# Layer block with feed-forward, S5 state-space and gated linear attention

A Trainium2 kernel in Tile, and a series of changes to it. Each change is traced through the code, then its result is given.

The kernel runs a normalised feed-forward stage, an S5 state-space branch, gated linear attention and an output merge over 1056 to 1072 columns cut into three chunks. `Weights` loads raw tiles on the sync queue and splits each into high and low parts, and `group` sums three products per k-slice on TensorE in PSUM. `Sched` steps Python generators once per matmul group, so the S5 pieces `tables`, `states` and `outputs` are written between the main matmuls. S5 data changes its partition layout by passing through the DRAM tiles `ub`, `kd` and `yb`. Tile derives the semaphore waits from tracked reads and writes, and a tile gets its slot only after the earlier tile in that slot has had its last access.

## The kernel

This version passes the check below. Parts that the changes do not touch are left out, as marked.

~~~python
from contextlib import ExitStack
import numpy as np
import concourse.bass as bass
from concourse import mybir
from concourse.masks import make_identity
P = 128
FT, FR, I32 = mybir.dt.float32, mybir.dt.float32r, mybir.dt.int32
AF, OP = mybir.ActivationFunctionType, mybir.AluOpType
EPS = 1e-6
GATE_TAU = 16.0
QSCALE = 128 ** -0.5
MAGIC = 12582912.0
TWO_PI_HI = 6.28125
TWO_PI_LO = 0.0019353071795864769
class Ops:
    def __init__(self, nc):
        self.nc = nc
    def tt(self, out, a, b, op, eng=None):
        (eng or self.nc.vector).tensor_tensor(out=out, in0=a, in1=b, op=op)
    def mul(self, out, a, b, eng=None):
        self.tt(out, a, b, OP.mult, eng)
    def add(self, out, a, b, eng=None):
        self.tt(out, a, b, OP.add, eng)
    def sub(self, out, a, b, eng=None):
        self.tt(out, a, b, OP.subtract, eng)
    def ts(self, out, a, s1, op0, s2=None, op1=None, eng=None):
        kw = {} if op1 is None else dict(op1=op1)
        (eng or self.nc.vector).tensor_scalar(out=out, in0=a, scalar1=s1, scalar2=s2, op0=op0, **kw)
    def stt(self, out, a, s, b, op0, op1):
        self.nc.vector.scalar_tensor_tensor(out=out, in0=a, scalar=s, in1=b, op0=op0, op1=op1)
    def cmul(self, ore, oim, ar, ai, br, bi, t1, t2, engs=None):
        e1, e2 = engs or (None, None)
        self.mul(t1, ar, br, e1)
        self.mul(t2, ai, bi, e2)
        self.mul(ore, ar, bi, e1)
        self.mul(oim, ai, br, e2)
        self.add(oim, ore, oim, e2)
        self.sub(ore, t1, t2, e1)
# ... lines 39 to 114 left out
def s5_powers(o, apr, api, L, br):
    (t1, t2) = L
    n = 1
    while n < 8:
        h = min(n, 8 - n)
        o.cmul(apr[:, n + 1:n + 1 + h], api[:, n + 1:n + 1 + h],
               apr[:, 1:1 + h], api[:, 1:1 + h],
               br(apr[:, n:n + 1], h), br(api[:, n:n + 1], h), t1[:, :h], t2[:, :h])
        n += h
        yield
class S5:
    NT = 146
    def __init__(self, ctx, tc, nc, A, ps_sm, par, ident, dram):
        self.tc, self.nc, self.A, self.ps_sm = tc, nc, A, ps_sm
        self.par, self.ident, self.dram = par, ident, dram
        self.o = Ops(nc)
        self.bp = ctx.enter_context(tc.tile_pool(name="s5base", bufs=1))
        b = self.bp
        self.apr = b.tile([P, 9, 32], FT, name="apr")
        self.api = b.tile([P, 9, 32], FT, name="api")
        self.cf = [b.tile([P, 32], FT, name=f"cf{i}") for i in range(2)]
        self.r8 = b.tile([P, 32], FT, name="r8")
        self.wp = [b.tile([P, 8, 32], FT, name=f"wp{i}") for i in range(2)]
        self.delta = b.tile([P, 16], FT, name="delta")
        self.pg = b.tile([64, 129], FT, name="pg")
        nc.sync.dma_start(self.pg, A["par2"])
        self.Ad = [dram.tile([8, 64, 64], FT, name=f"Ad{i}") for i in range(2)]
        self.kd = [dram.tile([P, 8, 16], FT, name=f"kd{i}") for i in range(8)]
        self.ub = [dram.tile([P, 8, self.NT], FT, name=f"ub{i}") for i in range(8)]
        self.yb = [dram.tile([P, 8, 138], FT, name=f"yb{i}") for i in range(8)]
    def base(self):
# ... lines 146 to 151 left out
        with self.tc.tile_pool(name="s5t", bufs=1) as tp:
            T = lambda n: tp.tile([P, 32], FT, name="a" + n)
# ... lines 154 to 161 left out
            L = [tp.tile([P, 4, 32], FT, name=f"L{i}") for i in range(2)]
# ... lines 163 to 190 left out
        with self.tc.tile_pool(name="s5t2", bufs=1) as tp:
            pg = self.pg
            def T2(n):
                one = n in ("dt",) or (n[0] == "d" and n != "den")
                return tp.tile([64, 1 if one else 64], FT, name="b" + n)
            d = yield from s5_base(o, nc, T2, pg[:, 0:64], pg[:, 64:128], pg[:, 128:129], [64, 64])
            pr = [tp.tile([64, 9, 64], FT, name=f"pr{i}") for i in range(2)]
            o.ts(pr[0][:, 1], d["Er"], 1.0, OP.add)
            nc.vector.tensor_copy(pr[1][:, 1], d["Ei"])
            L = [tp.tile([64, 4, 64], FT, name=f"LL{i}") for i in range(2)]
            yield from s5_powers(o, pr[0], pr[1], L, lambda a, h: a.to_broadcast([64, h, 64]))
            yield
            cp = [tp.tile([64, 8, 64], FT, name=f"cp{i}") for i in range(2)]
            crb, cib = (d[n][:, None, :].to_broadcast([64, 4, 64]) for n in ("cr", "ci"))
            nc.vector.tensor_copy(cp[0][:, 0], d["cr"])
            nc.vector.tensor_copy(cp[1][:, 0], d["ci"])
            for l in (1, 4):
                r = slice(l, l + 4)
                o.cmul(cp[0][:, r], cp[1][:, r], pr[0][:, r], pr[1][:, r], crb, cib, L[0], L[1])
                yield
            for i in range(2):
                for l in range(8):
                    nc.sync.dma_start(self.Ad[i][7 - l], cp[i][:, l])
            yield
    def open_u(self, ctx, pool):
        self.up = pool(ctx, "s5u")
        self.u_done = set()
        self.ust = [self.up.tile([P, 8, self.NT], FT, name=n, bufs=2 if n == "U" else 1) for n in ("U", "ust")]
        for t in self.ust:
            self.nc.gpsimd.memset(t[:, 4:8, 0:8], 0.0)
            self.nc.gpsimd.memset(t[:, 0:4, 138:146], 0.0)
    def open_pools(self, ctx, pool):
        self.tp = pool(ctx, "s5tab", bufs=2)
        self.wk = b = pool(ctx, "s5wk")
        nc, A = self.nc, self.A
        self.h0 = b.tile([P, 64, 8], FT, name="h0")
        self.xs = [b.tile([P, 32, 8], FT, name=f"xs{i}") for i in range(2)]
        self.fin = b.tile([P, 64], FT, name="fin")
        self.blk = [b.tile([P, 4, 32], FT, name=f"blk{i}") for i in range(2)]
        nc.sync.dma_start(self.h0, A["s5h0"])
        for t in self.blk:
            nc.gpsimd.memset(t, 0.0)
        self.toep = [self.wk.tile([P, 8, P], FT, name=f"toep{i}") for i in range(2)]
        for t in self.toep:
            nc.gpsimd.memset(t, 0.0)
    def put_u(self, k, t0, n, ps, last):
        nc = self.nc
        st = self.ust[min(k, 1)]
        npr = min(1024, t0 + n) - t0
        c0 = 10 + t0 // 8
        nc.scalar.activation(out=st[:, :, c0:c0 + npr // 8],
                             in_=ps[:, 0:npr].rearrange("p (n s) -> p s n", s=8), func=AF.Copy)
        if last:
            smp = ps[:, npr:npr + 32].rearrange("p (n s) -> p s n", s=4)
            nc.scalar.activation(out=st[:, 0:4, 0:8], in_=smp, func=AF.Copy)
            nc.scalar.activation(out=st[:, 4:8, 138:146], in_=smp, func=AF.Copy)
            nc.scalar.activation(out=st[:, :, 8:10],
                                 in_=ps[:, npr + 32:npr + 48].rearrange("p (n s) -> p s n", s=8), func=AF.Copy)
            nc.scalar.dma_start(self.ub[k], st)
            self.u_done.add(k)
    def tables(self, k):
        nc, o, A, tp = self.nc, self.o, self.A, self.tp
        js = slice(4 * k, 4 * k + 4)
        v, g = nc.vector, nc.gpsimd
        at = [tp.tile([P, 512], FT, name=f"at{i}", bufs=1) for i in range(2)]
        bt = [tp.tile([P, 512], FT, name=f"bt{i}", bufs=1) for i in range(2)]
        for i in range(2):
            nc.sync.dma_start(at[i], self.Ad[i][:, 8 * k:8 * k + 8, :].rearrange("s g p -> s (g p)")[None, :, :]
                              .to_broadcast([16, 8, 512]))
            nc.sync.dma_start(bt[i], A[("s5bT_re", "s5bT_im")[i]][:, 512 * k:512 * k + 512][:, None, :]
                              .to_broadcast([16, 8, 512]))
        cb = [tp.tile([P, 4, 16], FT, name=f"cb{i}", bufs=1) for i in range(4)]
        for t, n in zip(cb, ("s5c_re", "s5c_im", "s5b_re", "s5b_im")):
            nc.sync.dma_start(t, A[n][:, js])
        yield
        ca = [tp.tile([P, 4, 9, 16], FT, name=f"ca{i}", bufs=1) for i in range(2)]
        t = [tp.tile([P, 4, 9, 16], FT, name=f"ct{i}", bufs=1) for i in range(2)]
        sh = [P, 4, 9, 16]
        cr, ci = (cb[i][:, :, None, :].to_broadcast(sh) for i in range(2))
        ar, ai = (x[:, :, js].rearrange("p l j -> p j l")[:, :, :, None].to_broadcast(sh) for x in (self.apr, self.api))
        o.mul(t[0], cr, ar)
        o.mul(t[1], ci, ai)
        o.mul(ca[1], ci, ar, g)
        yield
        o.sub(ca[0], t[0], t[1])
        o.mul(t[0], cr, ai)
        o.add(ca[1], ca[1], t[0])
        u = [tp.tile([P, 4, 16], FT, name=f"bu{i}", bufs=1) for i in range(4)]
        fr, fi = (self.cf[i][:, js, None].to_broadcast([P, 4, 16]) for i in range(2))
        br, bi = cb[2:]
        o.mul(u[0], fr, br)
        o.mul(u[1], fi, bi)
        o.mul(u[2], fr, bi)
        o.mul(u[3], fi, br)
        for h in range(2):
            r = slice(64 * h, 64 * h + 64)
            o.sub(self.blk[0][r, :, 16 * h:16 * h + 16], u[0][r], u[1][r])
            o.stt(self.blk[1][r, :, 16 * h:16 * h + 16], u[2][r], -1.0, u[3][r], OP.mult, OP.subtract)
        yield
        pk = self.ps_sm()
        for i in range(2):
            for j in range(4):
                nc.tensor.matmul(pk[32 * j:32 * j + 32, :P], self.blk[i][:, j], ca[i][:, j, 0:8].rearrange("p l c -> p (l c)"),
                                 start=(i == 0), stop=(i == 1))
        cx = tp.tile([P, 8, P], FT, name="cx")
        cxv = cx.rearrange("p (j h) x -> p h j x", h=2)
        for h in range(2):
            r = slice(64 * h, 64 * h + 64)
            src = [ca[i][r, :, 1:9].rearrange("p j l c -> p j (l c)") for i in range(2)]
            nc.scalar.activation(out=cxv[0:64, h], in_=src[0], func=AF.Copy)
            nc.scalar.activation(out=cxv[64:128, h], in_=src[1], func=AF.Copy, scale=-1.0)
        yield
        kl = tp.tile([P, 8, 16], FT, name="kl", bufs=1)
        nc.scalar.activation(out=kl.rearrange("p l c -> p (l c)"), in_=pk[:, :P], func=AF.Copy)
        o.stt(kl[:, 0], self.delta, self.par[:, 44 + k:45 + k], kl[:, 0], OP.mult, OP.add)
        nc.sync.dma_start(self.kd[k], kl)
        rot = [tp.tile([P, 4, 130], FT, name=f"rot{i}") for i in range(2)]
        nc.gpsimd.memset(rot[0][:, :, 0:1], 1.0)
        nc.gpsimd.memset(rot[1][:, :, 0:1], 0.0)
        q = [tp.tile([P, 4, 9, 16], FT, name=f"ct{i}", bufs=1).rearrange("p a b c -> p (a b c)")[:, :256]
             .rearrange("p (j n) -> p j n", j=4) for i in range(2)]
        for i in range(8):
            n = 1 << i
            m = min(n, 130 - n)
            wr, wi = (self.wp[c][:, i, js, None].to_broadcast([P, 4, m]) for c in range(2))
            o.cmul(rot[0][:, :, n:n + m], rot[1][:, :, n:n + m], rot[0][:, :, 0:m], rot[1][:, :, 0:m], wr, wi,
                   q[0][:, :, :m], q[1][:, :, :m], engs=(g, g))
            if i == 5:
                yield
                toep = self.toep[k % 2]
                kdv = self.kd[k].rearrange("(g c) l x -> c g (l x)", c=16)
                for s in range(8):
                    nc.sync.dma_start(toep[s::8, :, 16 * s:], kdv[:, :, 0:128 - 16 * s])
        yield
        bx = tp.tile([P, 8, 2, 64], FT, name="bx", bufs=1)
        bv = [bx[:, :, i, :] for i in range(2)]
        V = lambda a: a.rearrange("p (g q) -> p g q", q=64)
        for i in range(2):
            x = [tp.tile([P, 4, 9, 16], FT, name=f"ct{c}", bufs=1).rearrange("p a b c -> p (a b c)")[:, :512] for c in range(2)]
            o.mul(x[0], at[0], bt[i])
            o.mul(x[1], at[1], bt[1 - i], g)
            (o.sub, o.add)[i](bv[i], V(x[0]), V(x[1]))
            if i == 0:
                yield
        self.tab = getattr(self, "tab", {})
        self.tab[k] = (cx, bx, toep, rot)
    def loadu(self, k):
        assert k in self.u_done
        U = self.up.tile([P, 8, self.NT], FT, name="U", bufs=2)
        self.nc.sync.dma_start(U, self.ub[k].rearrange("(g c) s n -> (c s) g n", c=16))
        self.U = getattr(self, "U", {})
        self.U[k] = U
    def states(self, k):
        nc, o, wk = self.nc, self.o, self.wk
        js = slice(4 * k, 4 * k + 4)
        v, g = nc.vector, nc.gpsimd
        cx, bx, toep, rot = self.tab.pop(k)
        U = self.U.pop(k)
        X = [wk.tile([P, 4, 138], FT, name=f"X{i}") for i in range(2)]
        d0 = wk.tile([P, 4, 130], FT, name="d0")
        nc.scalar.activation(out=d0, in_=self.r8[:, js, None].to_broadcast([P, 4, 130]), func=AF.Copy)
        nc.gpsimd.memset(d0[:, :, 0:1], 0.0)
        for b in range(4):
            px = self.ps_sm()
            for h in range(2):
                nc.tensor.matmul(px[:, h * 138:h * 138 + 138], bx[:, 2 * b + h].rearrange("p i q -> p (i q)"),
                                 U[:, 2 * b + h, 8:146], start=True, stop=True)
            for h in range(2):
                for i in range(2):
                    dst, src = X[i][64 * h:64 * h + 64, b], px[64 * i:64 * i + 64, h * 138:h * 138 + 138]
                    if h == 0 or i == 0:
                        nc.scalar.activation(out=dst, in_=src, func=AF.Copy)
                    else:
                        v.tensor_copy(dst, src)
        yield
        xr, xi = X[0][:, :, 0:130], X[1][:, :, 0:130]
        for i in range(2):
            g.tensor_copy(self.xs[i][:, js], X[i][:, :, 130:138])
        t = [wk.tile([P, 4, 130], FT, name=f"st{i}") for i in range(4)]
        o.mul(t[1], rot[1], xi, g)
        o.mul(t[0], rot[0], xr)
        o.mul(t[3], rot[1], xr, g)
        o.mul(t[2], rot[0], xi)
        yield
        G, S = (t[0], t[2]), (t[1], t[3])
        o.add(G[0], t[0], t[1])
        o.sub(G[1], t[2], t[3])
        F = lambda a: a.rearrange("p j n -> p (j n)")
        for i in range(2):
            v.tensor_tensor_scan(F(S[i]), F(d0), F(G[i]), 0.0, OP.mult, OP.add)
        yield
        HT = wk.tile([P, 8, 139], FT, name="HT", bufs=2)
        g.tensor_copy(HT[:, :, 0:8], self.h0[:, 8 * k:8 * k + 8])
        g.memset(HT[:, :, 8:9], 0.0)
        z = (xr, t[0], xi, t[2])
        o.mul(z[1], rot[1], S[1], g)
        o.mul(z[0], rot[0], S[0])
        o.mul(z[3], rot[0], S[1], g)
        o.mul(z[2], rot[1], S[0])
        HV = HT.rearrange("p (j h) n -> p h j n", h=2)
        yield
        for h in range(2):
            r = slice(64 * h, 64 * h + 64)
            o.sub(HV[0:64, h, :, 9:139], z[0][r], z[1][r])
            o.add(HV[64:128, h, :, 9:139], z[2][r], z[3][r])
        g.tensor_copy(self.fin[:, 8 * k:8 * k + 8, None], HT[:, :, 138:139])
        self.out_args = (toep, cx, HT, U)
    def outputs(self, k, dst):
        nc, wk = self.nc, self.wk
        v = nc.vector
        toep, cx, HT, U = self.out_args
        yield
        ysb = wk.tile([P, 8, 138], FT, name="ysb")
        for b in range(4):
            py = self.ps_sm()
            for h in range(2):
                q = 2 * b + h
                nc.tensor.matmul(py[:, h * 138:h * 138 + 138], toep[:, q], U[:, q, 0:138], start=True, stop=False)
                nc.tensor.matmul(py[:, h * 138:h * 138 + 138], cx[:, q], HT[:, q, 0:138], start=False, stop=True)
            nc.scalar.activation(out=ysb[:, 2 * b:2 * b + 2].rearrange("p g n -> p (g n)"), in_=py[:, :276], func=AF.Copy)
            if b == 1:
                yield
        ybv = self.yb[k].rearrange("(g c) t n -> t c g n", c=16)
        for s in range(8):
            nc.scalar.dma_start(ybv[s], ysb[16 * s:16 * s + 16])
        yield
        yield
        yt = wk.tile([P, 8, 138], FT, name="ysb")
        nc.sync.dma_start(yt, self.yb[k])
        yield
        yield
        y5 = wk.tile([P, NT2], FT, name="y5")
        nc.scalar.activation(out=y5[:, 0:1024].rearrange("p (n s) -> p s n", s=8), in_=yt[:, :, 10:138], func=AF.Gelu_apprx_tanh)
        nc.scalar.activation(out=y5[:, 1024:1056].rearrange("p (n s) -> p s n", s=4), in_=yt[:, 0:4, 0:8], func=AF.Gelu_apprx_tanh)
        nc.scalar.dma_start(dst, y5)
    def finish(self):
        nc, o = self.nc, self.o
        nc.sync.dma_start(self.A["o_s5fin"], self.fin)
        q = [self.wk.tile([P, 4, w], FT, name=n).rearrange("p j n -> p (j n)")[:, :256].rearrange("p (j b) -> p j b", b=8)
             for n, w in (("st0", 130), ("st1", 130), ("st2", 130), ("st3", 130), ("X0", 138), ("X1", 138))]
        nc.sync.dma_start(q[4], self.A["s5h0p_re"])
        nc.sync.dma_start(q[5], self.A["s5h0p_im"])
        ar, ai = (x[:, 4, :, None].to_broadcast([P, 32, 8]) for x in (self.apr, self.api))
        o.cmul(q[0], q[1], ar, ai, q[4], q[5], q[2], q[3])
        for i in range(2):
            o.add(q[i], q[i], self.xs[i])
            nc.sync.dma_start(self.A["o_s5smp"][i], q[i])
CH3 = [(0, 256), (256, 384), (640, 432)]
CH2 = [(0, 256), (256, 384), (640, 416)]
NMAX = 432
NT3, NT2 = 1072, 1056
FGROUPS = [[0, 1]] + [[4 * i + j + 2 for j in range(4)] for i in range(5)]
class Weights:
    AHEAD_SPLIT, AHEAD_LOAD = 2, 4
    def __init__(self, ctx, tc, nc, src, order):
        self.nc, self.src, self.order = nc, src, order
        self.rp = ctx.enter_context(tc.tile_pool(name="wraw", bufs=2))
        self.hp = ctx.enter_context(tc.tile_pool(name="wspl", bufs=3))
        self.nl = self.ns = 0
        self.raw, self.hl = {}, {}
    def load_to(self, n):
        while self.nl <= min(n, len(self.order) - 1):
            t = self.rp.tile([P, 1024], FT, name="wr")
            self.nc.sync.dma_start(t, self.src[self.order[self.nl]])
            self.raw[self.nl] = t
            self.nl += 1
    def split_to(self, n):
        while self.ns <= min(n, len(self.order) - 1):
            self.load_to(self.ns)
            r = self.raw.pop(self.ns)
            h = self.hp.tile([P, 1024], FR, name="wh")
            l = self.hp.tile([P, 1024], FR, name="wl")
            self.nc.scalar.activation(out=h, in_=r, func=AF.Copy)
            self.nc.vector.tensor_tensor(out=l, in0=r, in1=h.bitcast(FT), op=OP.subtract)
            self.hl[self.ns] = (h, l)
            self.ns += 1
    def get(self, i, oldest=None):
        first = i if oldest is None else oldest
        self.split_to(i)
        self.split_to(first + self.AHEAD_SPLIT)
        self.load_to(first + self.AHEAD_LOAD)
        for k in [k for k in self.hl if k < first]:
            del self.hl[k]
        return self.hl[i]
def build(ctx, tc, nc, A):
    o = Ops(nc)
    v, g, act, pe = nc.vector, nc.gpsimd, nc.scalar, nc.tensor
    E = ctx.enter_context
    def pool(ctx_, name, bufs=1, side="left"):
        return ctx_.enter_context(tc.tile_pool(name=name, bufs=bufs, side=side, reuse_waits="tile"))
    cs = pool(ctx, "const")
    dram = E(tc.tile_pool(name="scratch", bufs=1, space=bass.MemoryType.DRAM))
    ps = E(tc.tile_pool(name="psum", bufs=4, space=bass.MemoryType.PSUM))
    def ps_mm():
        return ps.tile([P, 512], FT, name="mm")
    def ps_sm():
        return ps.tile([P, 512], FT, name="sm")
    par = cs.tile([P, 148], FT, name="par")
    ident = cs.tile([P, P], FT, name="ident")
    eps = cs.tile([P, 1], FT, name="eps")
    one1 = cs.tile([P, 1], FT, name="one1")
# ... lines 492 to 494 left out
    W = Weights(ctx, tc, nc, A["wst"], A["order"])
    xa = pool(ctx, "acts")
    class Sched:
        def __init__(self):
            self.gens, self.n, self.q = [], 0, []
        def later(self, d, fn):
            self.q.append((self.n + d, fn))
        def slot(self):
            self.n += 1
            due = [f for (t, f) in self.q if t <= self.n]
            self.q = [(t, f) for (t, f) in self.q if t > self.n]
            for f in due:
                f()
            for gen in list(self.gens):
                if next(gen, "end") == "end":
                    self.gens.remove(gen)
        def flush(self):
            while self.q:
                self.slot()
        def drain(self, *gens):
            while any(x in self.gens for x in gens) if gens else self.gens:
                self.slot()
        def add(self, gen, wait=0):
            if wait:
                self.later(wait, lambda: self.gens.append(gen))
            else:
                self.gens.append(gen)
            return gen
    sch = Sched()
    def new_x(ch):
        return [tuple(xa.tile([P, 8, n], FR, name=f"x{i}{c}") for i in "hl") for c, (t0, n) in enumerate(ch)]
    def split(xh, xl, t, eng=None):
        act.activation(out=xh, in_=t, func=AF.Copy)
        (eng or v).tensor_tensor(out=xl, in0=t, in1=xh.bitcast(FT), op=OP.subtract)
    def group(ws, x, n, off=0, nk=8):
        p = ps_mm()[:, :n]
        wh, wl = ws
        for k in range(nk):
            b = slice(P * (off + k), P * (off + k + 1))
            xh, xl = x[k]
            pe.matmul(p, wh[:, b], xh, start=(k == 0), stop=False)
            pe.matmul(p, wh[:, b], xl, start=False, stop=False)
            pe.matmul(p, wl[:, b], xh, start=False, stop=(k == nk - 1))
        return p
    def xk(x, c):
        return [(x[c][0][:, k], x[c][1][:, k]) for k in range(8)]
    def tiles(jobs, ch, x, head=False, pair=False):
        jobs = list(jobs)
        seq = []
        cs_ = range(len(ch))
        if head:
            a, b = jobs[:2]
            seq += [(j, c, a[0]) for j in (a, b) for c in cs_[:-1]]
            seq += [(a, cs_[-1], a[0]), (b, cs_[-1], None)]
            jobs = jobs[2:]
        if pair:
            for a, b in zip(jobs[::2], jobs[1::2]):
                seq += [(j, c, a[0]) for c in cs_ for j in (a, b)]
        else:
            seq += [(j, c, None) for j in jobs for c in cs_]
        for (i, ev), c, old in seq:
            p = group(W.get(i, old), xk(x(c), c), ch[c][1])
            ev(c, ch[c][0], ch[c][1], p)
            sch.slot()
    def rsqrt(tp, src, n, scale, rows=P):
        x, y, t = (tp.tile([P, 4], FT, name=f"rq{i}", bufs=2)[:rows, :n] for i in range(3))
        s = tp.tile([P, 4], I32, name="rqs", bufs=2)[:rows, :n]
# ... lines 562 to 565 left out
        for _ in range(3):
            if n == 1:
                o.ts(t, y, y, OP.mult, x, OP.mult)
                o.ts(y, t, 1.5, OP.add, y, OP.mult)
            else:
                o.mul(t, y, y)
                o.mul(t, t, x)
                o.stt(y, t, 1.5, y, OP.add, OP.mult)
        return y
    class Norm:
        def __init__(self, tp, ch, h, gcol, out=None):
            self.tp, self.ch, self.h, self.gcol, self.out = tp, ch, h, gcol, out
            self.acc, self.x, self.pend = {}, {}, None
            self.done = set()
        def add(self, c, m):
            n = self.ch[c][1]
            if c not in self.acc:
                self.acc[c] = self.tp.tile([P, NMAX], FT, name="nacc", bufs=2)[:, :n]
                act.activation(out=self.acc[c], in_=self.h[c][:, m], func=AF.Square)
            else:
                self.lag()
                q = self.tp.tile([P, NMAX], FT, name="nsq", bufs=2)[:, :n]
                act.activation(out=q, in_=self.h[c][:, m], func=AF.Square)
                self.pend = (self.acc[c], q)
        def lag(self):
            if self.pend is not None:
                o.add(self.pend[0], self.pend[0], self.pend[1])
                self.pend = None
        def sums(self, c):
            self.lag()
            n = self.ch[c][1]
            self.cuts = [min(j, n - P) for j in range(0, n, P)]
            p = ps_sm()
            for j, q in enumerate(self.cuts):
                pe.matmul(p[:, j:j + 1], self.acc[c][:, q:q + P], one1, start=True, stop=True)
            self.rs = rsqrt(self.tp, p[:, 0:len(self.cuts)], len(self.cuts), 1.0 / 1024)
        def apply(self, c):
            t0, n = self.ch[c]
            r = ps_sm()[:, :n]
            for j, q in enumerate(self.cuts):
                pe.matmul(r[:, q:q + P], self.rs[:, j:j + 1].to_broadcast([P, P]), ident, start=True, stop=True)
            if self.out is None:
                self.x[c] = tuple(xa.tile([P, 8, n], FR, name=f"x{i}{c}") for i in "hl")
            for k in range(8):
                t = self.tp.tile([P, NMAX], FT, name="at", bufs=3)[:, :n]
                o.stt(t, self.h[c][:, k], par[:, self.gcol + k:self.gcol + k + 1], r, OP.mult, OP.mult)
                if self.out is None:
                    split(self.x[c][0][:, k], self.x[c][1][:, k], t, eng=g if k % 2 else v)
                else:
                    nc.sync.dma_start(self.out[:, k, t0:t0 + n], t)
            self.done.add(c)
        def fin(self, c, d=None):
            if d is None:
                self.sums(c)
                self.apply(c)
            else:
                sch.later(d, lambda: self.sums(c))
                sch.later(d + 1, lambda: self.apply(c))
        def get(self, c):
            while c not in self.done:
                sch.slot()
            return self.x
    def ffn(i, ch, h, xget, tp, nxt, corder):
        cs_ = range(len(ch))
        for gi, fs in enumerate(FGROUPS):
            kf = len(fs)
            nm = 8 // kf
            ah, al, sg = {}, {}, {}
            def ev_gate(c, t0, n, p, f):
                sg[c, f] = tp.tile([P, NMAX], FT, name="sg", bufs=4)
                act.activation(out=sg[c, f][:, :n], in_=p, func=AF.Silu)
            def ev_up(c, t0, n, p, f):
                t = tp.tile([P, NMAX], FT, name="at", bufs=3)[:, :n]
                o.mul(t, p, sg.pop((c, f))[:, :n])
                ah[c, f] = tp.tile([P, n], FR, name=f"ah{c}{fs.index(f)}")
                al[c, f] = tp.tile([P, n], FR, name=f"al{c}{fs.index(f)}")
                split(ah[c, f], al[c, f], t)
            jobs = []
            for f in fs:
                jobs.append((i, lambda c, t0, n, p, f=f: ev_gate(c, t0, n, p, f)))
                jobs.append((i + 1, lambda c, t0, n, p, f=f: ev_up(c, t0, n, p, f)))
                i += 2
            tiles(jobs, ch, xget, head=gi == 0)
            last = gi == len(FGROUPS) - 1
            def down(c, m, i):
                n = ch[c][1]
                p = group(W.get(i + m // nm), [(ah[c, f], al[c, f]) for f in fs], n,
                          off=(m % nm) * kf, nk=kf)
                o.stt(h[c][:, m], p, 0.5, h[c][:, m], OP.mult, OP.add)
            if not last:
                for m in range(8):
                    for c in cs_:
                        down(c, m, i)
                        sch.slot()
            else:
                for m in range(8):
                    for c in corder[:2]:
                        down(c, m, i)
                        nxt.add(c, m)
                        sch.slot()
                i += 8 // nm
                for c, d in zip(corder, (1, 3)):
                    nxt.fin(c, d)
                for m in range(8):
                    down(corder[2], m, i)
                    nxt.add(corder[2], m)
                    sch.slot()
                nxt.fin(corder[2], 2)
            i += 8 // nm
        return i
    hsp = dram.tile([P, 8, NT2], FT, name="h_spill")
    s5ctx = ctx.enter_context(ExitStack())
# ... lines 678 to 680 left out
    h = [hp.tile([P, 8, n], FT, name=f"h{c}") for c, (t0, n) in enumerate(CH3)]
# ... lines 682 to 691 left out
    for c in range(3):
        for m in range(8):
            n1.add(c, m)
        if c == 0:
            W.split_to(0)
            n1.fin(c)
        else:
            if c == 1:
                W.split_to(1)
            n1.fin(c, 2 * c - 1)
    s5 = S5(s5ctx, tc, nc, A, ps_sm, par, ident, dram)
    sch.add(s5.base(), wait=12)
    n2 = Norm(tp, CH3, h, 8)
    wi = ffn(0, CH3, h, n1.get, tp, n2, (0, 1, 2))
    s5.open_u(s5ctx, pool)
    for c, (t0, n) in enumerate(CH2):
        nc.sync.dma_start(hsp[:, :, t0:t0 + n], h[c][:, :, :n])
    u_jobs = [(wi + k, lambda c, t0, n, p, k=k: s5.put_u(k, t0, n, p, c == 2)) for k in range(8)]
    tiles(u_jobs[:2], CH3, n2.get, head=True)
    c1.close()
    ga = dram.tile([8, P, NT2], FT, name="gate_a")
    gb = dram.tile([8, P, NT2], FT, name="gate_b")
    y5d = dram.tile([8, P, NT2], FT, name="y5")
    c1 = ExitStack()
    tp = pool(c1, "p2")
    s5.open_pools(c1, pool)
    def s5_chain():
        for _, _y in enumerate(s5.tables(0)):
            yield
            if _ == 4:
                s5.loadu(0)
        prev = None
        for k in range(8):
            gens = [s5.states(k)] + ([s5.tables(k + 1)] if k < 7 else [])
            n = 0
            while gens:
                for x in list(gens):
                    if next(x, "end") == "end":
                        gens.remove(x)
                n += 1
                if n == 4 and k < 7:
                    s5.loadu(k + 1)
                if gens:
                    yield
            while prev in sch.gens:
                yield
            prev = sch.add(s5.outputs(k, y5d[k]))
    sch.add(s5_chain())
    tiles(u_jobs[2:], CH3, n2.get)
    wi += 8
    def ev_gate(c, t0, n, p, dst, m):
        t = tp.tile([P, NMAX], FT, name="gt", bufs=2)[:, :n]
        act.activation(out=t, in_=p, func=AF.Sigmoid)
        nc.scalar.dma_start(dst[m, :, t0:t0 + n], t)
    x2 = [n2.x[c] for c in range(3)]
    xg = [(a[:, :, :n], b[:, :, :n]) for (a, b), (t0, n) in zip(x2, CH2)]
    tiles([(wi + 8 * q + m, lambda c, t0, n, p, d=d, m=m: ev_gate(c, t0, n, p, d, m))
           for q, d in enumerate((gb, ga)) for m in range(8)], CH2, lambda c: xg)
    wi += 16
    sch.drain()
    s5.finish()
    c1.close()
    s5ctx.close()
    ogd = dram.tile([8, P, NT2], FT, name="og")
    tpool = pool(ctx, "tmp")
    tmp = lambda name: tpool.tile([P, NMAX], FT, name=name, bufs=2)
    cg = ExitStack()
    gp = pool(cg, "glr", side="right")
    glr = gp.tile([P, NT3], FT, name="glr")
    gup = gp.tile([P, 512], FT, name="gup")
    with ExitStack() as c1:
# ... lines 763 to 765 left out
        glw = tp.tile([P, 8, 16], FT, name="glw")
        nc.sync.dma_start(glw, A["w_glr"])
        gl2 = tp.tile([P, 8, P], FR, name="gl2")
        wv = gl2.rearrange("p k (r i m) -> p k r i m", r=4, i=2)
        src = glw[:, :, None, :].to_broadcast([P, 8, 4, 16])
        act.activation(out=wv[:, :, :, 0], in_=src, func=AF.Copy)
        o.sub(wv[:, :, :, 1], src, wv[:, :, :, 0].bitcast(FT))
        for c, (t0, n) in enumerate(CH3):
            p = ps_mm()[:, :n]
            for k in range(8):
                pe.matmul(p, gl2[:, k], x2[c][0][:, k], start=(k == 0), stop=False)
                pe.matmul(p, gl2[:, k], x2[c][1][:, k], start=False, stop=(k == 7))
            act.activation(out=glr[:, t0:t0 + n], in_=p, func=AF.Copy)
            sch.slot()
    tp = pool(cg, "gla", side="right")
    t_ = lambda sh, name, dt=FT, bufs=1: tp.tile(sh, dt, name=name, bufs=bufs)
# ... lines 782 to 804 left out
    PT = [t_([P, P], f"PT{i}") for i in range(2)]
# ... lines 806 to 811 left out
    def blocks(t):
        return (t[:, 0:1024].rearrange("p (i t) -> p i t", t=P), t[:, 1024:1056].rearrange("p (i t) -> p i t", t=4))
    def prep(hd, D):
        B = t_([P, NT3], "B")
        G = t_([P, NT3], "G")
# ... lines 817 to 843 left out
        G = t_([P, NT3], "G")
# ... lines 845 to 851 left out
        G = t_([P, NT3], "G")
# ... lines 853 to 859 left out
    def win(i):
        t = P * i if i < 8 else NT3 - P
        c = max(c for c in range(3) if CH3[c][0] <= t)
        return c, t - CH3[c][0], t
    def gla(hd, D):
# ... lines 865 to 884 left out
        def norm_rows(p, rows):
            sq = t_([P, 256], "sq")
            ss = t_([P, 1], "ss", bufs=2)
            act.activation(out=sq[:rows], in_=p, func=AF.Square, accum_out=ss[:rows])
            rs = rsqrt(tp, ss[:rows], 1, 1.0 / 256, rows)
            on = t_([P, 256], "on", bufs=2)
            act.activation(out=on[:rows], in_=p, func=AF.Copy, scale=rs)
            return on
        def B_(i):
            c, q, t = win(i)
            p = ps_sm()
            S = st["S"]
# ... lines 897 to 906 left out
        def C_(i):
            on = st.pop(("on", i))
            n = P if i < 8 else 32
            t = P * i
            sr = D["sr"]
            p = ps_sm()
            for e in range(2):
                pe.transpose(p[:, e * n:e * n + n], on[:n, P * e:P * e + P], ident[:n, :n])
            f = t_([P, 2, P], "ogf", bufs=2)[:, :, :n]
            for e in range(2):
                o.stt(f[:, e], p[:, e * n:e * n + n], par[:, 16 + 2 * hd + e:17 + 2 * hd + e], sr[:, e, t:t + n], OP.mult, OP.mult)
            nc.sync.dma_start(ogd[2 * hd:2 * hd + 2, :, t:t + n].rearrange("e p t -> p e t"), f)
# ... lines 919 to 927 left out
        S = t_([P, 256], "S", bufs=2)
# ... lines 929 to 966 left out
    def window(hd, wi, prev):
        D = {}
# ... lines 969 to 989 left out
        def ev_k(c, t0, n, p):
            for e in (kc, kd):
                o.mul(e[:, t0:t0 + n], p, e[:, t0:t0 + n])
        def ev_q(c, t0, n, p):
            for e in (qc, qi):
                o.stt(e[:, t0:t0 + n], p, QSCALE, e[:, t0:t0 + n], OP.mult, OP.mult)
# ... lines 996 to 999 left out
        D["sr"] = sr
        gen = sch.add(gla(hd, D), wait=2)
        def ev_r(c, t0, n, p, e):
            t = tmp("ta")[:, :n]
            act.activation(out=t, in_=p, func=AF.Sigmoid)
            o.mul(sr[:, e, t0:t0 + n], p, t)
# ... lines 1006 to 1011 left out
    s5d = dram.tile([8, P, NT2], FT, name="s5o")
# ... lines 1013 to 1024 left out
    def load_z(j):
        if j < len(seq):
            m, c = seq[j]
            t0, n = CH2[c]
            zb[m, c] = tmp("tb")[:, :n]
            nc.sync.dma_start(zb[m, c], gb[m, :, t0:t0 + n])
    def ev_b(c, t0, n, p, m):
        t = tmp("ta")[:, :n]
        act.activation(out=t, in_=p, func=AF.Sigmoid)
        o.mul(t, t, zb.pop((m, c)))
        load_z(3 * m + c + 2)
        sgb[m, c] = t
    def ev_a(c, t0, n, p, m):
        t = sgb.pop((m, c))
        o.mul(t, p, t)
        nc.sync.dma_start(s5d[m, :, t0:t0 + n], t)
    def glu(ms):
        tiles([(wi + 2 * m + e, lambda c, t0, n, p, m=m, ev=ev: ev(c, t0, n, p, m))
               for m in ms for e, ev in enumerate((ev_b, ev_a))], CH2, lambda c: y5, pair=True)
# ... lines 1044 to 1050 left out
    h = [h2.tile([P, 8, CH2[c][1]], FT, name=f"g{c}") for c in range(2)]
    cm_ = ExitStack()
    mp = pool(cm_, "mrg", side="right")
    og = [tuple(mp.tile([P, 8, n], FR, name=f"o{i}{c}") for i in "hl") for c, (t0, n) in enumerate(CH2)]
    def load_og():
        st = []
        for c, (t0, n) in enumerate(CH2):
            for k0 in range(0, 8, 2):
                s = mp.tile([P, 2, NMAX], FT, name="ogs", bufs=3)[:, :, :n]
# ... lines 1060 to 1080 left out
    def load_m(j):
        if j < len(seq):
            m, c = seq[j]
            t0, n = CH2[c]
            a, b = tmp("ta")[:, :n], tmp("tb")[:, :n]
            nc.sync.dma_start(a, ga[m, :, t0:t0 + n])
            nc.sync.dma_start(b, s5d[m, :, t0:t0 + n])
            ld[m, c] = (a, b)
    def ev_m(c, t0, n, p, m):
        a, b = ld.pop((m, c))
        t = mp.tile([P, NMAX], FT, name="mt", bufs=2)[:, :n]
        o.mul(t, p, a)
        o.add(t, t, b)
        load_m(3 * m + c + 2)
        split(mg[c][0][:, m], mg[c][1][:, m], t)
# ... lines 1096 to 1101 left out
    h.append(tp.tile([P, 8, CH2[2][1]], FT, name="g2"))
    nc.sync.dma_start(h[2], hsp[:, :, CH2[2][0]:])
    n3 = Norm(tp, CH2, h, 24)
    def w_out(m, c, j):
        p = group(W.get(j), xk(mg, c), CH2[c][1])
        o.add(h[c][:, m], p, h[c][:, m])
        n3.add(c, m)
        sch.slot()
# ... lines 1110 to 1123 left out
def _pair(x):
    r = x.shape[2:]
    y = x.reshape((32, 2, 64) + r).transpose((1, 2, 0) + tuple(range(3, 3 + len(r))))
    return np.ascontiguousarray(y.reshape((128, 32) + r))
def _mtiles(w):
    n = w.shape[1] // P
    return w.reshape(8, P, n, P).transpose(2, 1, 0, 3).reshape(n, P, 1024)
def _ffn_tiles(wg, wu, wd):
    g, u = _mtiles(wg), _mtiles(wu)
    d = wd.reshape(22, P, 8, P)
    out = []
    for fs in FGROUPS:
        for f in fs:
            out += [g[f], u[f]]
        nm = 8 // len(fs)
        for m in range(0, 8, nm):
            out.append(d[fs[0]:fs[-1] + 1, :, m:m + nm].transpose(1, 2, 0, 3).reshape(P, 1024))
    return out
# ... lines 1142 to 1181 left out
_OUTS = dict(o_y=(P, 8, NT2), o_s5fin=(P, 64), o_s5smp=(2, P, 32, 8), o_glap=(4, P, 256), o_glas=(4, P, 8, 256))
def _results(o):
    y = o["o_y"].transpose(2, 1, 0).reshape(NT2, 1024)
    f = o["o_s5fin"]
    s = o["o_s5smp"].reshape(2, 2, 64, 32, 8).transpose(0, 4, 3, 1, 2).reshape(2, 1, 8, 64, 64)
    return (y[None, :1024], y[1024:].reshape(8, 4, 1024), o["o_glap"][None, None],
            f[:64].T[None, None], f[64:].T[None, None],
            o["o_glas"].transpose(2, 0, 1, 3)[None], s[0], s[1])
def kernel(**inputs):
# ... lines 1191 to 1196 left out
    for name, a in ins.items():
        arrays[name] = a
        A[name] = nc.dram_tensor(name, a.shape, mybir.dt.from_np(a.dtype), kind="ExternalInput").ap()
    for name, shape in _OUTS.items():
        A[name] = nc.dram_tensor(name, shape, FT, kind="ExternalOutput").ap()
# ... lines 1202 to 1207 left out
~~~

## The check

Each version is built for the chip and then run in the instruction-level simulator with its race detector on. The run must end, and the outputs must be finite and agree with the reference within bounds. A version can fail by a data race (a PSUM bank conflict among them), a semaphore race, a deadlock, NaN or inf, wrong values, a read of memory that it has not written, or a refusal by the build. The simulator fills memory that was never written with NaN and refuses most reads of bytes that still belong to an earlier tile. Tile gives a tile its slot at its first write; tiles of one tag take their slots in the order in which the code first writes them, while other ready work may be reordered; a deadlock over slots is found when the kernel is built.

## Change 1, to the kernel above

~~~diff
--- before.py
+++ after.py
@@ -269,7 +269,7 @@
         cr, ci = (cb[i][:, :, None, :].to_broadcast(sh) for i in range(2))
         ar, ai = (x[:, :, js].rearrange("p l j -> p j l")[:, :, :, None].to_broadcast(sh) for x in (self.apr, self.api))
         o.mul(t[0], cr, ar)
-        o.mul(t[1], ci, ai)
+        o.mul(t[1], ci, ai, g)
         o.mul(ca[1], ci, ar, g)
         yield
         o.sub(ca[0], t[0], t[1])
@@ -314,13 +314,13 @@
             m = min(n, 130 - n)
             wr, wi = (self.wp[c][:, i, js, None].to_broadcast([P, 4, m]) for c in range(2))
             o.cmul(rot[0][:, :, n:n + m], rot[1][:, :, n:n + m], rot[0][:, :, 0:m], rot[1][:, :, 0:m], wr, wi,
-                   q[0][:, :, :m], q[1][:, :, :m], engs=(g, g))
+                   q[0][:, :, :m], q[1][:, :, :m], engs=(v, g))
             if i == 5:
                 yield
                 toep = self.toep[k % 2]
                 kdv = self.kd[k].rearrange("(g c) l x -> c g (l x)", c=16)
                 for s in range(8):
-                    nc.sync.dma_start(toep[s::8, :, 16 * s:], kdv[:, :, 0:128 - 16 * s])
+                    nc.sync.dma_start(toep[16 * s:16 * s + 16, :, 16 * s:], kdv[:, :, 0:128 - 16 * s])
         yield
         bx = tp.tile([P, 8, 2, 64], FT, name="bx", bufs=1)
         bv = [bx[:, :, i, :] for i in range(2)]
~~~

The change moves one product in `tables` to GpSimd, splits the `rot` `cmul` between VectorE and GpSimd, and writes each `toep` block to 16 consecutive partitions instead of every eighth. Two things are to be checked: whether `cmul` on two engines reads `ore` for `oim` before the final subtract overwrites it, and whether the rows of `toep` follow the same partition order as the rows of `U`.

`cmul` writes `ore` with `self.mul(ore, ar, bi, e1)` on VectorE, reads it in `self.add(oim, ore, oim, e2)` on GpSimd, and only then issues `self.sub(ore, t1, t2, e1)`. The subtract overwrites what the add reads, and it reads `t2`, which GpSimd wrote. Tile tracks both accesses and makes VectorE wait. Since m is at most n, columns `0:m` never meet `n:n + m`. `rot` stays right, and the moved product `t[1]` is tracked the same way.

`loadu` still fills `U` through `"(g c) s n -> (c s) g n"`, so channel c at step s stands on partition 8c + s. The new `toep[16 * s:16 * s + 16, :, 16 * s:]` puts that pair's row on 16s + c. The matmul of `toep[:, q]` with `U[:, q, 0:138]` contracts row p with row p. Equality needs 7c = 15s, which only partitions 0 and 127 meet.

Partition 1 multiplies the row for step 0, channel 1 by the input of step 1, channel 0. `ysb`, `y5` and the layer output are therefore wrong. `bx` keeps the `[16, 8, 512]` order, so the states remain right.

Verdict: it gives wrong values.

Result: the version gave wrong values.

~~~text
output 0 (1, 1024, 1024): relative error 9.100e-02 (under 2e-2 is asked for); farthest at (0, 959, 297): -265.58892822265625 for -368.8565979003906
output 1 (8, 4, 1024): relative error 8.010e-02 (under 2e-2 is asked for); farthest at (1, 1, 538): 115.47628021240234 for 46.76277160644531
output 2 (1, 1, 4, 128, 256): relative error 2.603e-06 (under 2e-2 is asked for); farthest at (0, 0, 3, 21, 76): 2317.250244140625 for 2317.23828125
output 3 (1, 1, 64, 64): relative error 1.019e-06 (under 2e-2 is asked for); farthest at (0, 0, 58, 5): -0.11590208113193512 for -0.11590281873941422
output 4 (1, 1, 64, 64): relative error 1.047e-06 (under 2e-2 is asked for); farthest at (0, 0, 29, 0): 0.17356349527835846 for 0.17356449365615845
[cut]
~~~

## Change 2, to the kernel above

~~~diff
--- before.py
+++ after.py
@@ -255,10 +255,10 @@
         at = [tp.tile([P, 512], FT, name=f"at{i}", bufs=1) for i in range(2)]
         bt = [tp.tile([P, 512], FT, name=f"bt{i}", bufs=1) for i in range(2)]
         for i in range(2):
-            nc.sync.dma_start(at[i], self.Ad[i][:, 8 * k:8 * k + 8, :].rearrange("s g p -> s (g p)")[None, :, :]
-                              .to_broadcast([16, 8, 512]))
-            nc.sync.dma_start(bt[i], A[("s5bT_re", "s5bT_im")[i]][:, 512 * k:512 * k + 512][:, None, :]
-                              .to_broadcast([16, 8, 512]))
+            nc.sync.dma_start(at[i], self.Ad[i][:, 8 * k:8 * k + 8, :].rearrange("s g p -> s (g p)")[:, None, :]
+                              .to_broadcast([8, 16, 512]))
+            nc.sync.dma_start(bt[i], A[("s5bT_re", "s5bT_im")[i]][:, 512 * k:512 * k + 512][None, :, :]
+                              .to_broadcast([8, 16, 512]))
         cb = [tp.tile([P, 4, 16], FT, name=f"cb{i}", bufs=1) for i in range(4)]
         for t, n in zip(cb, ("s5c_re", "s5c_im", "s5b_re", "s5b_im")):
             nc.sync.dma_start(t, A[n][:, js])
@@ -269,7 +269,7 @@
         cr, ci = (cb[i][:, :, None, :].to_broadcast(sh) for i in range(2))
         ar, ai = (x[:, :, js].rearrange("p l j -> p j l")[:, :, :, None].to_broadcast(sh) for x in (self.apr, self.api))
         o.mul(t[0], cr, ar)
-        o.mul(t[1], ci, ai)
+        o.mul(t[1], ci, ai, g)
         o.mul(ca[1], ci, ar, g)
         yield
         o.sub(ca[0], t[0], t[1])
@@ -314,13 +314,13 @@
             m = min(n, 130 - n)
             wr, wi = (self.wp[c][:, i, js, None].to_broadcast([P, 4, m]) for c in range(2))
             o.cmul(rot[0][:, :, n:n + m], rot[1][:, :, n:n + m], rot[0][:, :, 0:m], rot[1][:, :, 0:m], wr, wi,
-                   q[0][:, :, :m], q[1][:, :, :m], engs=(g, g))
+                   q[0][:, :, :m], q[1][:, :, :m], engs=(v, g))
             if i == 5:
                 yield
                 toep = self.toep[k % 2]
                 kdv = self.kd[k].rearrange("(g c) l x -> c g (l x)", c=16)
                 for s in range(8):
-                    nc.sync.dma_start(toep[s::8, :, 16 * s:], kdv[:, :, 0:128 - 16 * s])
+                    nc.sync.dma_start(toep[16 * s:16 * s + 16, :, 16 * s:], kdv[:, :, 0:128 - 16 * s])
         yield
         bx = tp.tile([P, 8, 2, 64], FT, name="bx", bufs=1)
         bv = [bx[:, :, i, :] for i in range(2)]
@@ -337,7 +337,9 @@
     def loadu(self, k):
         assert k in self.u_done
         U = self.up.tile([P, 8, self.NT], FT, name="U", bufs=2)
-        self.nc.sync.dma_start(U, self.ub[k].rearrange("(g c) s n -> (c s) g n", c=16))
+        ubv = self.ub[k].rearrange("(g c) s n -> s c g n", c=16)
+        for s in range(8):
+            self.nc.sync.dma_start(U[16 * s:16 * s + 16], ubv[s])
         self.U = getattr(self, "U", {})
         self.U[k] = U
     def states(self, k):
@@ -348,7 +350,7 @@
         U = self.U.pop(k)
         X = [wk.tile([P, 4, 138], FT, name=f"X{i}") for i in range(2)]
         d0 = wk.tile([P, 4, 130], FT, name="d0")
-        nc.scalar.activation(out=d0, in_=self.r8[:, js, None].to_broadcast([P, 4, 130]), func=AF.Copy)
+        nc.gpsimd.tensor_copy(d0, self.r8[:, js, None].to_broadcast([P, 4, 130]))
         nc.gpsimd.memset(d0[:, :, 0:1], 0.0)
         for b in range(4):
             px = self.ps_sm()
@@ -412,7 +414,7 @@
                 yield
         ybv = self.yb[k].rearrange("(g c) t n -> t c g n", c=16)
         for s in range(8):
-            nc.scalar.dma_start(ybv[s], ysb[16 * s:16 * s + 16])
+            nc.sync.dma_start(ybv[s], ysb[16 * s:16 * s + 16])
         yield
         yield
         yt = wk.tile([P, 8, 138], FT, name="ysb")
@@ -575,7 +577,7 @@
     class Norm:
         def __init__(self, tp, ch, h, gcol, out=None):
             self.tp, self.ch, self.h, self.gcol, self.out = tp, ch, h, gcol, out
-            self.acc, self.x, self.pend = {}, {}, None
+            self.acc, self.x = {}, {}
             self.done = set()
         def add(self, c, m):
             n = self.ch[c][1]
@@ -583,16 +585,10 @@
                 self.acc[c] = self.tp.tile([P, NMAX], FT, name="nacc", bufs=2)[:, :n]
                 act.activation(out=self.acc[c], in_=self.h[c][:, m], func=AF.Square)
             else:
-                self.lag()
                 q = self.tp.tile([P, NMAX], FT, name="nsq", bufs=2)[:, :n]
                 act.activation(out=q, in_=self.h[c][:, m], func=AF.Square)
-                self.pend = (self.acc[c], q)
-        def lag(self):
-            if self.pend is not None:
-                o.add(self.pend[0], self.pend[0], self.pend[1])
-                self.pend = None
+                o.add(self.acc[c], self.acc[c], q)
         def sums(self, c):
-            self.lag()
             n = self.ch[c][1]
             self.cuts = [min(j, n - P) for j in range(0, n, P)]
             p = ps_sm()
~~~

The change reorders the rows of `at`, `bt`, `toep` and `U`, moves some `tables` and `states` work between engines, issues the `ysb` stores from `nc.sync`, and adds `nsq` at once in `Norm`. Two things are to be checked: whether `at`, `bt`, `toep` and `U` all place step and channel on the same partitions, and whether `yt` takes the `ysb` slot and reads `yb` only after all eight stores.

`at` now broadcasts with `[:, None, :]` to `[8, 16, 512]`, which places step s on partitions 16s to 16s + 15. `bt` uses `[None, :, :]`, which repeats the 16 channels under every step, giving row 16s + c. `toep[16 * s:16 * s + 16, ...]` and `U[16 * s:16 * s + 16]` from `ubv[s]` use row 16s + c too, and eight blocks cover all 128 partitions. The products of `bx` and of `toep` with `U` therefore contract matching rows. The columns of `toep` still start at `16 * s`, so `ysb` leaves with row 16t + c, which `ybv[s]` expects.

The `ysb` tag has one slot. `yt` is first written by its load, which must wait for the release of `ysb`, after all eight stores. That load also reads `yb[k]`, which those stores write, so Tile waits for their completion whichever queue issued them. `while prev in sch.gens` holds back the next `outputs` until the activations that read `yt` into `y5` are written. In `states`, the `memset` on `d0` is ordered after its copy. In `Norm`, each `nsq` is added before `sums` reads `acc`.

Verdict: it passes the check.

Result: the version passed the check.

## Change 3, to the kernel above

~~~diff
--- before.py
+++ after.py
@@ -248,29 +248,42 @@
                                  in_=ps[:, npr + 32:npr + 48].rearrange("p (n s) -> p s n", s=8), func=AF.Copy)
             nc.scalar.dma_start(self.ub[k], st)
             self.u_done.add(k)
+    def load_ab(self, k):
+        nc, A = self.nc, self.A
+        js = slice(4 * k, 4 * k + 4)
+        t = [self.wk.tile([P, 4, 130], FT, name=f"st{i}").rearrange("p j n -> p (j n)")[:, :512] for i in range(4)]
+        for i in range(2):
+            nc.sync.dma_start(t[i], self.Ad[i][:, 8 * k:8 * k + 8, :].rearrange("s g p -> s (g p)")[None, :, :]
+                              .to_broadcast([16, 8, 512]))
+            nc.sync.dma_start(t[2 + i], A[("s5bT_re", "s5bT_im")[i]][:, 512 * k:512 * k + 512][:, None, :]
+                              .to_broadcast([16, 8, 512]))
+        cb = [self.tp.tile([P, 4, 16], FT, name=f"cb{i}", bufs=1) for i in range(4)]
+        for c, n in zip(cb, ("s5c_re", "s5c_im", "s5b_re", "s5b_im")):
+            nc.sync.dma_start(c, A[n][:, js])
+        self.ab = (t[0:2], t[2:4], cb)
     def tables(self, k):
-        nc, o, A, tp = self.nc, self.o, self.A, self.tp
+        nc, o, tp = self.nc, self.o, self.tp
         js = slice(4 * k, 4 * k + 4)
         v, g = nc.vector, nc.gpsimd
-        at = [tp.tile([P, 512], FT, name=f"at{i}", bufs=1) for i in range(2)]
-        bt = [tp.tile([P, 512], FT, name=f"bt{i}", bufs=1) for i in range(2)]
+        at, bt, cb = self.ab
+        def ct():
+            return [tp.tile([P, 4, 9, 16], FT, name=f"ct{i}", bufs=1) for i in range(2)]
+        bx = tp.tile([P, 8, 2, 64], FT, name="bx")
+        V = lambda a: a.rearrange("p (g q) -> p g q", q=64)
         for i in range(2):
-            nc.sync.dma_start(at[i], self.Ad[i][:, 8 * k:8 * k + 8, :].rearrange("s g p -> s (g p)")[None, :, :]
-                              .to_broadcast([16, 8, 512]))
-            nc.sync.dma_start(bt[i], A[("s5bT_re", "s5bT_im")[i]][:, 512 * k:512 * k + 512][:, None, :]
-                              .to_broadcast([16, 8, 512]))
-        cb = [tp.tile([P, 4, 16], FT, name=f"cb{i}", bufs=1) for i in range(4)]
-        for t, n in zip(cb, ("s5c_re", "s5c_im", "s5b_re", "s5b_im")):
-            nc.sync.dma_start(t, A[n][:, js])
+            x = [c.rearrange("p a b c -> p (a b c)")[:, :512] for c in ct()]
+            o.mul(x[0], at[0], bt[i])
+            o.mul(x[1], at[1], bt[1 - i])
+            (o.sub, o.add)[i](bx[:, :, i, :], V(x[0]), V(x[1]))
         yield
         ca = [tp.tile([P, 4, 9, 16], FT, name=f"ca{i}", bufs=1) for i in range(2)]
-        t = [tp.tile([P, 4, 9, 16], FT, name=f"ct{i}", bufs=1) for i in range(2)]
+        t = ct()
         sh = [P, 4, 9, 16]
         cr, ci = (cb[i][:, :, None, :].to_broadcast(sh) for i in range(2))
         ar, ai = (x[:, :, js].rearrange("p l j -> p j l")[:, :, :, None].to_broadcast(sh) for x in (self.apr, self.api))
+        o.mul(ca[1], ci, ar, g)
         o.mul(t[0], cr, ar)
         o.mul(t[1], ci, ai)
-        o.mul(ca[1], ci, ar, g)
         yield
         o.sub(ca[0], t[0], t[1])
         o.mul(t[0], cr, ai)
@@ -305,33 +318,25 @@
         o.stt(kl[:, 0], self.delta, self.par[:, 44 + k:45 + k], kl[:, 0], OP.mult, OP.add)
         nc.sync.dma_start(self.kd[k], kl)
         rot = [tp.tile([P, 4, 130], FT, name=f"rot{i}") for i in range(2)]
-        nc.gpsimd.memset(rot[0][:, :, 0:1], 1.0)
-        nc.gpsimd.memset(rot[1][:, :, 0:1], 0.0)
-        q = [tp.tile([P, 4, 9, 16], FT, name=f"ct{i}", bufs=1).rearrange("p a b c -> p (a b c)")[:, :256]
-             .rearrange("p (j n) -> p j n", j=4) for i in range(2)]
+        v.memset(rot[0][:, :, 0:1], 1.0)
+        v.memset(rot[1][:, :, 0:1], 0.0)
+        q = [c.rearrange("p a b c -> p (a b c)")[:, :256].rearrange("p (j n) -> p j n", j=4) for c in ct()]
         for i in range(8):
             n = 1 << i
             m = min(n, 130 - n)
             wr, wi = (self.wp[c][:, i, js, None].to_broadcast([P, 4, m]) for c in range(2))
+            e = v if i < 5 else g
             o.cmul(rot[0][:, :, n:n + m], rot[1][:, :, n:n + m], rot[0][:, :, 0:m], rot[1][:, :, 0:m], wr, wi,
-                   q[0][:, :, :m], q[1][:, :, :m], engs=(g, g))
-            if i == 5:
+                   q[0][:, :, :m], q[1][:, :, :m], engs=(e, e))
+            if i == 4:
                 yield
-                toep = self.toep[k % 2]
-                kdv = self.kd[k].rearrange("(g c) l x -> c g (l x)", c=16)
-                for s in range(8):
-                    nc.sync.dma_start(toep[s::8, :, 16 * s:], kdv[:, :, 0:128 - 16 * s])
-        yield
-        bx = tp.tile([P, 8, 2, 64], FT, name="bx", bufs=1)
-        bv = [bx[:, :, i, :] for i in range(2)]
-        V = lambda a: a.rearrange("p (g q) -> p g q", q=64)
-        for i in range(2):
-            x = [tp.tile([P, 4, 9, 16], FT, name=f"ct{c}", bufs=1).rearrange("p a b c -> p (a b c)")[:, :512] for c in range(2)]
-            o.mul(x[0], at[0], bt[i])
-            o.mul(x[1], at[1], bt[1 - i], g)
-            (o.sub, o.add)[i](bv[i], V(x[0]), V(x[1]))
-            if i == 0:
-                yield
+        if k < 7:
+            self.load_ab(k + 1)
+        yield
+        toep = self.toep[k % 2]
+        kdv = self.kd[k].rearrange("(g c) l x -> c g (l x)", c=16)
+        for s in range(8):
+            nc.sync.dma_start(toep[s::8, :, 16 * s:], kdv[:, :, 0:128 - 16 * s])
         self.tab = getattr(self, "tab", {})
         self.tab[k] = (cx, bx, toep, rot)
     def loadu(self, k):
@@ -415,8 +420,9 @@
             nc.scalar.dma_start(ybv[s], ysb[16 * s:16 * s + 16])
         yield
         yield
-        yt = wk.tile([P, 8, 138], FT, name="ysb")
+        yt = wk.tile([P, 8, 138], FT, name="yt")
         nc.sync.dma_start(yt, self.yb[k])
+        yield
         yield
         yield
         y5 = wk.tile([P, NT2], FT, name="y5")
@@ -716,11 +722,13 @@
     tp = pool(c1, "p2")
     s5.open_pools(c1, pool)
     def s5_chain():
-        for _, _y in enumerate(s5.tables(0)):
+        s5.load_ab(0)
+        yield
+        yield
+        for _ in s5.tables(0):
             yield
-            if _ == 4:
-                s5.loadu(0)
-        prev = None
+        s5.loadu(0)
+        yield
         for k in range(8):
             gens = [s5.states(k)] + ([s5.tables(k + 1)] if k < 7 else [])
             n = 0
@@ -733,9 +741,7 @@
                     s5.loadu(k + 1)
                 if gens:
                     yield
-            while prev in sch.gens:
-                yield
-            prev = sch.add(s5.outputs(k, y5d[k]))
+            sch.add(s5.outputs(k, y5d[k]))
     sch.add(s5_chain())
     tiles(u_jobs[2:], CH3, n2.get)
     wi += 8
~~~

The change prefetches table inputs through `load_ab` into tiles tagged `st0` to `st3`, computes `bx` first, gives `yt` its own tag, and drops the wait on `prev`. Two things are to be checked: whether `load_ab` and `states` use the `st` slots in turn, with `bx` computed between, and whether successive `outputs` can overlap while `toep`, `ysb` and `yt` keep their data until last read.

`load_ab(k + 1)`, written in the sixth segment of `tables(k)`, fills `st0` to `st3`, one slot each. In round 1 of iteration k, `tables(k + 1)` computes `bx`, the last reader of those four tiles. `states(k)` first writes its own `st` tiles in round 2 and last reads them in round 5, at `HV`. `load_ab(k + 2)` follows in round 6. Each holder's last read is thus written before the next tile's first write, so every slot wait points backwards. `cb` is read in segments 2 and 3, also before round 6.

Call the slot that adds `outputs(k - 1)` slot 0; round r of iteration k runs in slot r - 1. That generator reads `toep` in slots 2 and 3, stores `ysb` in 3, loads `yt` in 5 and reads it in 8. The same `toep` buffer is rewritten in round 7, slot 6. The next `outputs` is added in slot 6, so it writes `ysb` in 8 and `yt` in 11. In the last iteration, with five rounds, it is added in slot 4: `ysb` in 6, `yt` in 9. All fall after the last reads, so overlap is harmless.

Verdict: it passes the check.

Result: the version passed the check.

## Change 4, on top of change 2

~~~diff
--- before.py
+++ after.py
@@ -577,7 +577,7 @@
     class Norm:
         def __init__(self, tp, ch, h, gcol, out=None):
             self.tp, self.ch, self.h, self.gcol, self.out = tp, ch, h, gcol, out
-            self.acc, self.x = {}, {}
+            self.acc, self.x, self.pend = {}, {}, None
             self.done = set()
         def add(self, c, m):
             n = self.ch[c][1]
@@ -585,10 +585,16 @@
                 self.acc[c] = self.tp.tile([P, NMAX], FT, name="nacc", bufs=2)[:, :n]
                 act.activation(out=self.acc[c], in_=self.h[c][:, m], func=AF.Square)
             else:
+                self.lag()
                 q = self.tp.tile([P, NMAX], FT, name="nsq", bufs=2)[:, :n]
                 act.activation(out=q, in_=self.h[c][:, m], func=AF.Square)
-                o.add(self.acc[c], self.acc[c], q)
+                self.pend = (self.acc[c], q)
+        def lag(self):
+            if self.pend is not None:
+                o.add(self.pend[0], self.pend[0], self.pend[1])
+                self.pend = None
         def sums(self, c):
+            self.lag()
             n = self.ch[c][1]
             self.cuts = [min(j, n - P) for j in range(0, n, P)]
             p = ps_sm()
@@ -716,7 +722,6 @@
             yield
             if _ == 4:
                 s5.loadu(0)
-        prev = None
         for k in range(8):
             gens = [s5.states(k)] + ([s5.tables(k + 1)] if k < 7 else [])
             n = 0
@@ -729,9 +734,7 @@
                     s5.loadu(k + 1)
                 if gens:
                     yield
-            while prev in sch.gens:
-                yield
-            prev = sch.add(s5.outputs(k, y5d[k]))
+            sch.add(s5.outputs(k, y5d[k]))
     sch.add(s5_chain())
     tiles(u_jobs[2:], CH3, n2.get)
     wi += 8
~~~

The change restores the deferred `pend` addition in `Norm` and lets `s5_chain` add each `outputs` generator without waiting for the previous one. Two things are to be checked: whether every pending `nsq` is added to its `acc` before `sums` reads it, and whether the single `ysb` slot, shared by `ysb` and `yt`, can pass between successive `outputs`, the shorter last iteration included, without a circular wait.

`add` calls `lag` before it sets a new `pend`, and `sums` calls `lag` before its matmuls read `acc`. At most one `nsq` is ever pending, and it is added first, so the sums are complete.

The `ysb` tag has one slot for both `ysb` and `yt`. Count slots from the one that adds `outputs(6)`: it loads `yt` in slot 5 and reads it with the Gelu activations in slot 7. The last iteration holds only `states(7)`, five segments, so `outputs(7)` is added in slot 4 and first writes `ysb` in slot 6, between that load and those reads.

That write is a ScalarE copy from `py`, and it needs the slot that `yt` holds. `yt` is released only after the Gelu activations, ScalarE work written later, which also need its load to land. The kernel is traced inside `tc.manual_schedule()`, so ScalarE issues its instructions in the order written and they stand behind the copy. The next `wh` split stands there too: both `wr` slots stay held and the next weight load waits. The circle is closed and the build deadlocks.

Verdict: it deadlocks.

Result: the version deadlocked.

~~~text
DeadlockException: Deadlock detected!
Tile ysb_11187 (needed by I-11193, InstActivation from kernel.py::412) is waiting for a slot of tag 'ysb' (without tag= or offset=, a tile's tag is its name) of pool 's5wk' (bufs=1); all of that tag's slots are held by ysb_11157.
Tile wr_11204 (needed by I-11205, InstDMACopy from kernel.py::456) is waiting for a slot of tag 'wr' (without tag= or offset=, a tile's tag is its name) of pool 'wraw' (bufs=2); all of that tag's slots are held by wr_10950, wr_11094.
If the tiles on a line above must be live at the same time, raise bufs= for their tag or give some of them another tag.
  line 1201, in kernel: with _tile.TileContext(nc) as tc, ExitStack() as ctx:
~~~

## Change 5, on top of change 3

~~~diff
--- before.py
+++ after.py
@@ -589,16 +589,10 @@
                 self.acc[c] = self.tp.tile([P, NMAX], FT, name="nacc", bufs=2)[:, :n]
                 act.activation(out=self.acc[c], in_=self.h[c][:, m], func=AF.Square)
             else:
-                self.lag()
                 q = self.tp.tile([P, NMAX], FT, name="nsq", bufs=2)[:, :n]
                 act.activation(out=q, in_=self.h[c][:, m], func=AF.Square)
-                self.pend = (self.acc[c], q)
-        def lag(self):
-            if self.pend is not None:
-                o.add(self.pend[0], self.pend[0], self.pend[1])
-                self.pend = None
+                o.add(self.acc[c], self.acc[c], q)
         def sums(self, c):
-            self.lag()
             n = self.ch[c][1]
             self.cuts = [min(j, n - P) for j in range(0, n, P)]
             p = ps_sm()
@@ -613,7 +607,7 @@
             if self.out is None:
                 self.x[c] = tuple(xa.tile([P, 8, n], FR, name=f"x{i}{c}") for i in "hl")
             for k in range(8):
-                t = self.tp.tile([P, NMAX], FT, name="at", bufs=3)[:, :n]
+                t = self.tp.tile([P, NMAX], FT, name="at", bufs=2)[:, :n]
                 o.stt(t, self.h[c][:, k], par[:, self.gcol + k:self.gcol + k + 1], r, OP.mult, OP.mult)
                 if self.out is None:
                     split(self.x[c][0][:, k], self.x[c][1][:, k], t, eng=g if k % 2 else v)
@@ -641,10 +635,10 @@
                 sg[c, f] = tp.tile([P, NMAX], FT, name="sg", bufs=4)
                 act.activation(out=sg[c, f][:, :n], in_=p, func=AF.Silu)
             def ev_up(c, t0, n, p, f):
-                t = tp.tile([P, NMAX], FT, name="at", bufs=3)[:, :n]
+                t = tp.tile([P, NMAX], FT, name="at", bufs=2)[:, :n]
                 o.mul(t, p, sg.pop((c, f))[:, :n])
-                ah[c, f] = tp.tile([P, n], FR, name=f"ah{c}{fs.index(f)}")
-                al[c, f] = tp.tile([P, n], FR, name=f"al{c}{fs.index(f)}")
+                ah[c, f] = tp.tile([P, n], FR, name=f"ah{c}{f % 4}")
+                al[c, f] = tp.tile([P, n], FR, name=f"al{c}{f % 4}")
                 split(ah[c, f], al[c, f], t)
             jobs = []
             for f in fs:
~~~

The change adds each `nsq` to `acc` at once, reduces the `at` tag to two slots, and names `ah` and `al` by `f % 4` instead of position in the group. Two things are to be checked: whether `f % 4` is distinct within every group, with each tag's earlier tile released by `down`, and whether two `at` slots suffice for `apply` and `ev_up` without a circular wait.

`FGROUPS` is [0, 1] followed by five runs of four consecutive numbers starting at 2. Four consecutive numbers have four different remainders: [2, 3, 4, 5] gives 2, 3, 0, 1, and so do the later runs. Each group therefore uses distinct tags among `ah{c}0` to `ah{c}3`, with the same shape per chunk. Every `down` of a group, which reads `ah[c, f]` and `al[c, f]`, is written before the next group's `tiles` call. A tag's earlier tile has had its last read before `split` writes the new one, so its release waits on nothing later.

Both users of the `at` tag now declare `bufs=2`, so the tag is consistent. In `apply`, `o.stt` writes `t`, and the `split` or the output store that reads it follows in the same trip. In `ev_up`, `o.mul` is followed by `split`. No other `at` tile is written between a write and its readers. The third tile thus waits only for instructions written before it, and no circle can form.

Each `nsq` is squared on ScalarE and added at once on VectorE; `sums` reads `acc` after these tracked additions.

Verdict: it passes the check.

Result: the version passed the check.

## Change 6, to the kernel above

~~~diff
--- before.py
+++ after.py
@@ -401,6 +401,7 @@
         toep, cx, HT, U = self.out_args
         yield
         ysb = wk.tile([P, 8, 138], FT, name="ysb")
+        ct = lambda a: a.rearrange("p (t c) -> p c t", c=16)
         for b in range(4):
             py = self.ps_sm()
             for h in range(2):
@@ -410,9 +411,7 @@
             nc.scalar.activation(out=ysb[:, 2 * b:2 * b + 2].rearrange("p g n -> p (g n)"), in_=py[:, :276], func=AF.Copy)
             if b == 1:
                 yield
-        ybv = self.yb[k].rearrange("(g c) t n -> t c g n", c=16)
-        for s in range(8):
-            nc.scalar.dma_start(ybv[s], ysb[16 * s:16 * s + 16])
+        nc.scalar.dma_start(self.yb[k].rearrange("(g c) t n -> (c t) g n", c=16), ysb)
         yield
         yield
         yt = wk.tile([P, 8, 138], FT, name="ysb")
~~~

The change defines a helper `ct` in `outputs` and replaces the eight stores of `ysb` into `yb` by one store through a `(c t) g n` view. Two things are to be checked: whether the partition order in which the matmuls leave `ysb` is the `(c t)` order of that view, and whether `yt` takes the `ysb` slot and reads `yb` only after the store has landed.

`toep[s::8, :, 16 * s:]` takes `(l x)` columns, so lag l and channel x of step s fall on column 16(s + l) + x. `cx` is built from `"p j l c -> p j (l c)"`, which gives column 16l + c. As stationary operands, these columns become the output partitions of `py`, because a matmul computes `lhsT.T @ rhs` (the Trainium skill, "TensorE: Matmul & The Clock Gate"). `ysb` therefore holds step t, channel c on partition 16t + c.

The new view `"(g c) t n -> (c t) g n"` numbers its first axis 8c + t. The two orders agree only where 15t = 7c, at partitions 0 and 127. Partition 1, which is step 0 of channel 1, is stored as step 1 of channel 0. The helper `ct` is never called and reorders nothing.

`yt` needs the single `ysb` slot, released only after this store, and its load reads `yb[k]`, which the store writes; Tile waits for both. The order in time holds, but the data read is permuted. `y5` and the layer output are wrong, while `fin` and `xs` come from `states` and are untouched.

Verdict: it gives wrong values.

Result: the version gave wrong values.

~~~text
output 0 (1, 1024, 1024): relative error 9.451e-02 (under 2e-2 is asked for); farthest at (0, 393, 281): 181.60716247558594 for 285.1800231933594
output 1 (8, 4, 1024): relative error 8.270e-02 (under 2e-2 is asked for); farthest at (0, 0, 926): 200.6416778564453 for 125.5547866821289
output 2 (1, 1, 4, 128, 256): relative error 2.603e-06 (under 2e-2 is asked for); farthest at (0, 0, 3, 21, 76): 2317.250244140625 for 2317.23828125
output 3 (1, 1, 64, 64): relative error 1.019e-06 (under 2e-2 is asked for); farthest at (0, 0, 58, 5): -0.11590208113193512 for -0.11590281873941422
output 4 (1, 1, 64, 64): relative error 1.047e-06 (under 2e-2 is asked for); farthest at (0, 0, 29, 0): 0.17356349527835846 for 0.17356449365615845
[cut]
~~~
